# A change to a kernel

A Trainium2 kernel in raw Bass. Each change is traced through the code before it is run; then its result is given, and at the end why.

## The inputs

From the reference program:

~~~python
D_MODEL = 1024
BATCH = 1
SEQ = 512
DEPTH = 1
SSD_EXPAND = 2
D_INNER = SSD_EXPAND * D_MODEL
SSD_HEAD_DIM = 64
SSD_HEADS = D_INNER // SSD_HEAD_DIM
SSD_GROUPS = 8
SSD_STATE = 128
SSD_CONV = 5
SSD_CHUNK = 128
CONV_DIM = D_INNER + 2 * SSD_GROUPS * SSD_STATE
ATTN_HEAD_DIM = 64
ATTN_Q_HEADS = D_MODEL // ATTN_HEAD_DIM
ATTN_KV_HEADS = 4
ATTN_WIDTH = ATTN_Q_HEADS * ATTN_HEAD_DIM
KV_WIDTH = ATTN_KV_HEADS * ATTN_HEAD_DIM
WINDOW = 128
BLOCK = 128
N_BUCKETS = 32
MAX_DISTANCE = 128
D_FF = 4 * D_MODEL
EPS = 1e-6
IN_SPLITS = (D_INNER, CONV_DIM, 2 * SSD_HEADS, ATTN_WIDTH, KV_WIDTH, KV_WIDTH, 2 * D_MODEL)
N_IN = sum(IN_SPLITS)
DEPTH_2 = 2
N_A_LAYERS = DEPTH_2 // 2
N_B_LAYERS = DEPTH_2 - N_A_LAYERS
CHUNK = 128
A_WIDTH = 2 * D_MODEL
A_GROUPS = 8
A_GROUP_CH = A_WIDTH // A_GROUPS
HEAD_DIM = 64
N_Q_HEADS = D_MODEL // HEAD_DIM
N_KV_HEADS = 4
Q_PER_KV = N_Q_HEADS // N_KV_HEADS
B_WIDTH = N_Q_HEADS * HEAD_DIM
KV_WIDTH_2 = N_KV_HEADS * HEAD_DIM
def setup_inputs(seed=0):
    out = dict(first_inputs(seed))
    for name, value in second_inputs(seed + 1).items():
        if name != "x":
            out[name + "_2"] = value
    return out
def setup_inputs(seed=0):
    import zlib
    import numpy as np
    out = dict(_drawn_inputs(seed))
    spreads = {}
    factors = {'attn_sink': 8.0, 'a_ln_g_2': 3.626, 'a_ln_b_2': 8.0}
    for name, (base, spread) in spreads.items():
        noise = np.random.default_rng([zlib.crc32(name.encode()), seed]).standard_normal(out[name].shape)
        drawn = base * np.exp(spread * noise) if base else spread * noise
        out[name] = __import__('jax').numpy.asarray(drawn.astype(out[name].dtype))
    for name, factor in factors.items():
        out[name] = (out[name] * factor).astype(out[name].dtype)
    return out
~~~

## The kernel

This version passes the check below. Parts that the changes do not touch are left out, as marked.

~~~python
from contextlib import ExitStack
import math
import numpy as np
import concourse.bass as bass
from concourse import mybir
F32 = mybir.dt.float32
FR = mybir.dt.float32r
ALU = mybir.AluOpType
ACT = mybir.ActivationFunctionType
AX = mybir.AxisListType
P = 128
TOK = 512
NT = TOK // P
# ... lines 14 to 17 left out
G = 8
R = 4
HP = 64
GW = R * HP
NH = G * R
# ... lines 23 to 29 left out
PC = {}
# ... lines 31 to 34 left out
    PC[_name] = _n
    _n += _w
NPAR = _n
C_ID, C_U, C_L, C_SLOPE = 0, 128, 256, 384
NCONST = 400
class Chain:
    def __init__(self, eng, sem):
        self.eng, self.sem, self.n, self.i, self.n0, self.per = eng, sem, 0, None, 0, 0
# ... lines 43 to 47 left out
    def count(self, ins):
        self.n += 1
        ins.then_inc(self.sem, 1)
# ... lines 51 to 54 left out
        self.i, self.per, self.n0 = i, per, self.n
# ... lines 56 to 58 left out
def two_blocks(nc, d, out):
    ctx = ExitStack()
    with ctx:
        map_start = (nc.sbuf_base + 31) // 32 * 32
        def at(name, offset, shape, dt=F32):
            return nc.alloc_sbuf_tensor_at(name, shape, dt, offset=map_start + offset)
        def sem(name):
            return ctx.enter_context(nc.semaphore(name))
        KB = 1024
        A0, B0, W0, RAW0, X0, R0, C0 = 0, 32 * KB, 96 * KB, 128 * KB, 144 * KB, 160 * KB, 198 * KB
# ... lines 69 to 75 left out
        par = at("par", C0 + 1600, [P, NPAR])
# ... lines 77 to 79 left out
        cs_sb = at("cs_sb", c_at + 1 * KB, [P, NT, 64])
        e_cs = at("e_cs", c_at + 2 * KB, [P, NT, 64])
        e_st = at("e_st", c_at + 3 * KB, [P, NT, 64])
        dec = at("dec", c_at + 4 * KB, [P, 2, 2, NH])
        small = at("small", c_at + 4 * KB + 512, [P, 80])
        ssq = at("ssq", c_at + 5 * KB - 192, [P, NT * G])
        assert c_at + 5 * KB - 192 + 128 <= 212863
        ident = const[:, C_ID:C_ID + P]
        mask_u = const[:, C_U:C_U + P]
        mask_l = const[:, C_L:C_L + P]
        def col(name, i, n=1):
            return par[:, PC[name] + i:PC[name] + i + n]
        xn0 = at("xn0", B0, [P, NT, DM])
        junk0 = at("junk0", B0 + 16 * KB, [P, DM])
        wdt_raw = at("wdt_raw", B0 + 20 * KB, [P, KT, 64])
# ... lines 95 to 101 stand in the diff
        ones = at("ones", B0 + 41 * KB, [P, P])
        dt_t = at("dt_t", B0 + 42 * KB, [64, TOK])
        y_all = at("y_all", X0, [P, NT, DI])
        x_tok = at("x_tok", B0, [P, NT, GW])
# ... lines 106 to 109 left out
        dmat = [at(f"dmat{h}", B0 + (20 + 4 * h) * KB, [P, 2, TOK]) for h in range(R)]
# ... lines 111 to 114 left out
        u_raw = at("u_raw", R0 + 16 * KB, [P, 4, TOK])
        u_acc = at("u_acc", R0 + 24 * KB, [P, 4, TOK])
        e_buf = [at("e_buf0", R0 + 32 * KB, [P, TOK]), at("e_buf1", R0 + 34 * KB, [P, TOK])]
# ... lines 118 to 153 left out
        wsT = at("wsT", R0 + 32 * KB, [P, G, P])
        junk2 = at("junk2", B0, [P, DI])
        ws_cur = at("ws_cur", R0 + 36 * KB, [P, 2, P])
        class Spare:
            def __init__(self, name, hi, lo):
                self.tiles_hi = [at(f"{name}_hi{k}", o, [P, NCOL], FR) for k, o in enumerate(hi)]
                self.tiles_lo = [at(f"{name}_lo{k}", o, [P, NCOL], FR) for k, o in enumerate(lo)]
# ... lines 161 to 163 left out
                return self.tiles_lo[k][:, :] if k < len(self.tiles_lo) else w_lo[:, k, :]
        NSP = 6
        spare1 = Spare("spare1", [B0 + (16 + 2 * k) * KB for k in range(KT)], [B0 + (48 + 2 * k) * KB for k in range(NSP)])
        spare2 = Spare("spare2", [B0 + 2 * k * KB for k in range(KT)], [B0 + o * KB for o in (34, 36, 38, 42, 44, 46)])
# ... lines 168 to 174 stand in the diff
        lo_done = sem("lo_done")
        step_done = sem("step_done")
        bank_full = sem("bank_full")
        bank_free = sem("bank_free")
        def one_up(count):
            return count + 1
        def load_quarter(eng, p, q):
            if isinstance(p, int):
                src = d["w_stream"][p, q]
            else:
                src = d["w_stream"][bass.ds(p, 1), q].rearrange("o p n -> p (o n)")
            eng.dma_start(raw[:, 2 * q:2 * q + 2, :].rearrange("p k n -> p (k n)"), src) \
               .then_inc(raw_landed[q], 16)
        def make_hi(eng, p, k, first=False):
# ... lines 189 to 192 left out
            eng.activation(w_hi[:, k, :], raw[:, k, :], ACT.Copy).then_inc(hi_done, 1)
        def make_lo(eng, p, k):
            eng.wait_ge(hi_done, p * 8 + k + 1)
            eng.tensor_tensor(w_lo[:, k, :], raw[:, k, :], w_hi[:, k, :].bitcast(F32),
                              ALU.subtract).then_inc(lo_done, 1)
        def spare_hi(eng, spare, p, k):
            if k % 2 == 0:
                eng.wait_ge(raw_landed[k // 2], (p + 1) * 16)
            eng.activation(spare.hi(k), raw[:, k, :], ACT.Copy).then_inc(hi_done, 1)
        def spare_lo(eng, spare, p, k):
# ... lines 203 to 205 left out
            eng.tensor_tensor(spare.lo(k), raw[:, k, :], spare.hi(k).bitcast(F32), ALU.subtract).then_inc(lo_done, 1)
        def next_hi(eng, p, k):
# ... lines 208 to 210 left out
            eng.activation(w_hi[:, k, :], raw[:, k, :], ACT.Copy).then_inc(hi_done, 1)
        def main_step(eng, p, k, act_hi, act_lo, feature_major, og, first=True, last=True, free_wait=True,
                      before=None, after=None):
            eng.wait_ge(lo_done, p * 8 + k + 1)
            for m in range(4):
                if first and k == 0 and free_wait:
                    eng.wait_ge(bank_free, (og - 1) * 4 + m + 1)
# ... lines 218 to 233 left out
        def part_step(eng, p, k, act_hi, act_lo, feature_major, og, part, first=True, last=True, spare=None):
# ... lines 235 to 239 left out
            for m in range(4) if feature_major else part:
                if first and k == 0 and not (feature_major and part[0]):
                    eng.wait_ge(bank_free, (og - 1) * 4 + m + 1)
# ... lines 243 to 249 left out
                for n, (lhs, rhs) in enumerate(passes):
                    mm = eng.matmul(out, lhs, rhs, start=(first and k == 0 and n == 0), stop=(last and k == KT - 1 and n == 2))
# ... lines 252 to 254 left out
                elif last and k == KT - 1 and (end or not feature_major):
# ... lines 256 to 260 left out
                eng.wait_ge(step_done, p * 8 + 8)
        x_landed = [sem(f"x_landed{m}") for m in range(NT)]
        par_landed, const_landed, wdt_landed = sem("par_landed"), sem("const_landed"), sem("wdt_landed")
        rel_landed = sem("rel_landed")
# ... lines 265 to 271 stand in the diff
            def __init__(self, name, src, outs, tiles=KT, src_col=0, banks=(0, 1)):
                self.src, self.outs, self.tiles, self.src_col, self.banks = src, outs, tiles, src_col, banks
                self.turned, self.hi, self.ready = sem(name + "_turned"), sem(name + "_hi"), sem(name + "_ready")
            def pe(self, eng, ks=None, norm=None):
                for k in ks if ks is not None else range(self.tiles):
# ... lines 277 to 279 left out
                    for m in range(NT):
# ... lines 281 to 283 left out
                        t = eng.transpose(b[:, m * P:m * P + P], self.src[:, m, c:c + P], ident)
                    t.then_inc(self.turned, 1)
            def act(self, eng, ks=None):
                for k in ks if ks is not None else range(self.tiles):
                    eng.wait_ge(self.turned, k + 1)
                    for gain, hi, lo in self.outs:
                        eng.activation(hi(k), ab[self.banks[k % 2]][:, :], ACT.Copy, scale=gain(k)).then_inc(self.hi, 1)
            def dve(self, eng, ks=None):
                for k in ks if ks is not None else range(self.tiles):
                    eng.wait_ge(self.hi, (k + 1) * len(self.outs))
                    for gain, hi, lo in self.outs:
                        eng.scalar_tensor_tensor(lo(k), ab[self.banks[k % 2]][:, :], gain(k), hi(k).bitcast(F32),
                                                 ALU.mult, ALU.subtract).then_inc(self.ready, 1)
        HALVES = ((0, 1), (2, 3))
        class HalfOperand:
# ... lines 299 to 303 left out
            def at(self, i):
                return i % KT, slice(i // KT * 2 * P, i // KT * 2 * P + 2 * P)
# ... lines 306 to 314 left out
            def act(self, eng, i):
                k, t = self.at(i)
                eng.wait_ge(self.turned, i + 1)
                for gain, hi, lo in self.outs:
                    eng.activation(hi(k)[:, t], self.bank(i)[:, 0:2 * P], ACT.Copy, scale=gain(k)).then_inc(self.hi, 1)
            def dve(self, eng, i):
                k, t = self.at(i)
                eng.wait_ge(self.hi, (i + 1) * len(self.outs))
                for gain, hi, lo in self.outs:
                    eng.scalar_tensor_tensor(lo(k)[:, t], self.bank(i)[:, 0:2 * P], gain(k), hi(k)[:, t].bitcast(F32),
                                             ALU.mult, ALU.subtract).then_inc(self.ready, 1)
# ... lines 326 to 330 left out
        class RowNorm:
# ... lines 332 to 361 left out
            def pool(self, eng):
                eng.wait_ge(norm_ms, self.i + 1)
                v = small[:, self.s:self.s + NT]
                eng.tensor_tensor(v, v, minus_half.broadcast_to((P, NT)), ALU.pow).then_inc(norm_rs, 1)
# ... lines 366 to 374 left out
        class Residual:
# ... lines 376 to 379 left out
            def dve_take(self, eng, n, add=False, og=None, p=None, ms=range(NT)):
                og = self.og + n if og is None else og
                p = self.p + (n + 1) * self.np - 1 if p is None else p
                for m in ms:
                    wait_full(eng, p, og, m)
                    f = fb[:, m, n * NCOL:(n + 1) * NCOL]
                    if add:
                        eng.tensor_tensor(f, f, mb[m][:, :], ALU.add).then_inc(bank_free, 1)
                    else:
                        eng.tensor_copy(f, mb[m][:, :]).then_inc(bank_free, 1)
            def act_sq(self, eng, n, og=None, ms=range(NT)):
                og = self.og + n if og is None else og
                for m in ms:
                    i = n * NT + m
                    eng.wait_ge(bank_free, og * 4 + m + 1)
# ... lines 395 to 418 left out
        def row_bcast(ap, off, n):
            return bass.AP(ap.tensor, off, [[0, P], [1, n]])
        norm0 = RowNorm(0, xn0, junk0, 4)
        op0 = NormOperand("op0", xn0, [to_a(lambda k: col("pre_mix", k))])
# ... lines 423 to 444 stand in the diff
            return v.unsqueeze(3).broadcast_to((P, cn, R, HP))
        NORMED = G - 2
        def norm_group(eng, g):
            y = y_all[:, :, g * GW:(g + 1) * GW]
            f = ssq[:, g * NT:(g + 1) * NT].unsqueeze(2).broadcast_to((P, NT, GW))
# ... lines 450 to 457 stand in the diff
            b = ab[2 + bank]
            for c in range(NT):
                cs = slice(c * P, c * P + P)
                if part == 1:
                    x = eng.matmul(b[:, cs], u_acc[:, 2, cs], c_st[:, cs], start=True, stop=True)
# ... lines 463 to 477 stand in the diff
                    x = eng.matmul(ab[c // 2][:, (c % 2) * GW + r * HP:(c % 2) * GW + r * HP + HP],
# ... lines 479 to 485 stand in the diff
            eng.wait_ge(aux_free[bank], g * 5 + (3, 4, 4)[i])
            for n in (2 * i, 2 * i + 1):
                c, dr = OFF[n]
                h = c - 1 if dr == 0 else 2 - c
                x = eng.matmul(ab[2 + bank][:, (n % 2) * GW:(n % 2) * GW + GW], c_st[:, c * P:c * P + P], hst[:, h, dr, :],
                               start=True, stop=True)
            x.then_inc(off_full, 1)
# ... lines 493 to 497 left out
        class Attention:
# ... lines 499 to 506 left out
            def act_take_kv(self, eng, p, og):
                for m in range(4):
                    wait_full(eng, p, og, m)
                    dst = kt_sb[:, m, :] if m < 2 else vt_sb[:, m - 2, :]
                    eng.activation(dst, mb[m][:, :], ACT.Copy).then_inc(bank_free, 1)
            def pe_turn_v(self, eng, og):
                for j in range(2):
                    eng.wait_ge(bank_free, og * 4 + 3 + j)
# ... lines 515 to 517 left out
            def act_v(self, eng):
                for j in range(2):
                    eng.wait_ge(v_turned, self.b + j + 1)
                    eng.activation(v_sb[:, :, j * P:j * P + P], ab[j][:, :].rearrange("p (c n) -> p c n", c=NT),
                                   ACT.Copy).then_inc(v_in, 1)
            def act_take_k(self, eng, j):
                eng.wait_ge(logits, one_up(j * 32 + self.b * 32))
                for half in range(2):
                    rows = slice(half * HP, half * HP + HP)
                    for to in (half, 1 - half):
                        eng.activation(self.k_hh[half][to * HP:to * HP + HP, :],
                                       kt_sb[rows, bass.ds(j, 1), :].rearrange("p o n -> p (o n)"), ACT.Copy).then_inc(k_hi, 1)
            def dve_take_k(self, eng, j):
                for half in range(2):
                    rows = slice(half * HP, half * HP + HP)
                    eng.wait_ge(k_hi, j * 4 + (self.b * 4 + 2 * half + 2))
                    for to in (half, 1 - half):
                        eng.tensor_tensor(self.k_ll[half][to * HP:to * HP + HP, :], kt_sb[rows, bass.ds(j, 1), :].rearrange("p o n -> p (o n)"),
                                          self.k_hh[half][rows, :].bitcast(F32), ALU.subtract).then_inc(k_lo, 1)
            def act_take_q(self, eng, j, p, og):
                for m in range(4):
                    wait_full(eng, p, og, m)
                    for half in range(2):
                        rows = slice(half * HP, half * HP + HP)
                        eng.activation(self.q_hl[half][rows, m, :], mb[m][rows, :], ACT.Copy, scale=0.125).then_inc(q_hi, 1)
            def dve_take_q(self, eng, j):
                for m in range(4):
# ... lines 545 to 549 left out
                    lo.then_inc(bank_free, 1)
            def pe_logits(self, eng, j, t, c, og):
                half, r = t // 4, t % 4
                if t < 4 and c == 0:
                    eng.wait_ge(bank_free, og * 4 + (t + 1))
# ... lines 555 to 612 left out
            def act_exp(self, eng, j, t, cs):
# ... lines 614 to 620 left out
                for c in cs:
                    eng.activation(pr[t % 2][:, c, 0:self.w], lg[t % 2][:, c, 0:self.w], ACT.Exp,
                                   bias=small[:, ng + c:ng + c + 1],
                                   accum_out=small[:, sm + c:sm + c + 1]).then_inc(exp_done, 1)
                if NT - 1 in cs:
                    eng.activation(small[:, 44 + 4 * (t % 2):48 + 4 * (t % 2)], small[:, ng:ng + NT], ACT.Exp,
                                   bias=self.sink_col(j, t)).then_inc(sink_exp, 1)
# ... lines 628 to 718 left out
        def dve_turn(dve, ch, res, norm, op, **take):
# ... lines 720 to 722 left out
            def scale(m):
# ... lines 724 to 820 left out
        def _(pool):
# ... lines 822 to 833 left out
            def ssd_pool(gp, half):
                g = gp * 2 + half
                for dr in range(2):
                    pool.wait_ge(xdt_done, g * 2 + dr + 1)
                    pool.tensor_tensor(xw[:, dr].rearrange("p c (r q) -> p c r q", r=R), xdt[:, dr].rearrange("p c (r q) -> p c r q", r=R),
                                       per_head(e_st, 0, NT, dr, g), ALU.mult).then_inc(xw_done, 1)
# ... lines 840 to 854 left out
            pool.tensor_tensor(f, f, minus_half.broadcast_to((P, NORMED * NT)), ALU.pow).then_inc(y_rs, 1)
# ... lines 856 to 860 left out
            pool.tensor_tensor(f, f, minus_half.broadcast_to((P, (G - NORMED) * NT)), ALU.pow).then_inc(y_rs, 1)
# ... lines 862 to 871 left out
            pool.tensor_tensor(v, v, minus_half.broadcast_to((P, NT)), ALU.pow).then_inc(v_rs, 1)
# ... lines 873 to 882 left out
        def _(act):
# ... lines 884 to 887 left out
            def load(dst, src, signal):
                act.dma_start(dst, src).then_inc(signal, 16)
# ... lines 890 to 900 left out
            act.activation(wdt_hi[:, :, :], wdt_raw[:, :, :], ACT.Copy).then_inc(dt_w_hi, 1)
# ... lines 902 to 904 left out
            act.wait_ge(dt_pe, 1)
            act.activation(dt_t[:, :], ab[2][0:64, :], ACT.Copy).then_inc(dt_act, 1)
            act.wait_ge(dt_dve, 1)
            act.activation(sp_t[2][:, :, :], sp_t[1][:, :, :], ACT.Exp, scale=-1.0).then_inc(dt_act, 1)
            act.activation(sp_t[7][:, 0, :], col("a_log", 0, 64), ACT.Exp).then_inc(dt_act, 1)
            hi(1, range(0, 5))
            act.wait_ge(dt_pe, 3)
            act.activation(cs_sb[:, :, :].rearrange("p c h -> p (c h)"), ab[1][:, 0:256], ACT.Copy).then_inc(dt_act, 1)
            act.wait_ge(dt_act, 4)
            act.activation(e_cs[:, :, :], cs_sb[:, :, :], ACT.Exp).then_inc(dt_act, 1)
            tot = ab[0][:, 0:256].rearrange("p (c h) -> p c h", h=64)
            for step in range(2):
                for dr in range(2):
                    c = 1 + step if dr == 0 else 2 - step
                    act.activation(dec[:, step, dr, :], tot[:, c, dr * NH:(dr + 1) * NH], ACT.Exp).then_inc(dt_act, 1)
# ... lines 920 to 927 stand in the diff
            def take_x(p):
# ... lines 929 to 934 stand in the diff
                act.activation(c_st[:, :] if m == 3 else u_acc[:, m, :], u_acc[:, m, :], ACT.Silu).then_inc(silu_done, 1)
            def take_turned(g, part):
                act.wait_ge(turned, g * 4 + part + 1)
                if part == 0:
                    act.activation(b_tok[:, :, :].rearrange("p c n -> p (c n)"), ab[2][:, :], ACT.Copy).then_inc(aux_free[0], 1)
                else:
                    t = part - 2
# ... lines 942 to 960 stand in the diff
                def slots(a, b):
                    for s in range(a, b):
                        q = half * 12 + s
# ... lines 964 to 988 stand in the diff
                        act.activation(sz[:, m, :], mb[m][:, :], ACT.Silu).then_inc(bank_free, 1)
                slots(7, 8)
                if not last:
                    silu(g + 1, 0)
                    act.wait_ge(off_full, g * 3 + 3)
                    silu(g + 1, 1)
# ... lines 995 to 1005 stand in the diff
                act.wait_ge(gated, g + 1)
                for c in range(NT):
                    if c:
                        act.wait_ge(y_sq, g * 4 + c)
                    act.activation(sq_t[:, :], y_group(g)[:, c, :], ACT.Square,
                                   accum_out=ssq[:, bass.ds(g * NT + c, 1)]).then_inc(y_sq, 1)
            with act.Fori(0, 3) as gp:
                ssd_act(gp, 0)
# ... lines 1014 to 1019 stand in the diff
                op_y.act(act, [k + 2])
            hi(P_SSD + 2, [6, 7])
            hi(P_SSD + 3, [0, 1])
# ... lines 1023 to 1025 left out
            with act.Fori(0, 2) as j:
                act.wait_ge(step_done, 8 * P_QG)
                act.wait_ge(biased, one_up(j * 32))
                act.wait_ge(rel_stored, 16)
                act.dma_start(bias8[:, :, :], rel_bias(j)).then_inc(bias_landed, 16)
                act.wait_ge(bank_free, j * 8 + 4 * O_QG)
# ... lines 1032 to 1038 left out
                for m in range(4):
                    act.wait_ge(bank_free, j * 8 + (4 * (O_QG + 1) + m + 1))
                    act.activation(gt[:, m, :], gt[:, m, :], ACT.Tanh, scale=0.5).then_inc(g_tanh, 1)
            for n in range(2):
                if n == 0:
                    act.wait_ge(bank_free, 4 * O_GA)
                    load_bgate(2)
                    hi(P_GA + 1)
                if n == 0:
                    act.wait_ge(bank_free, 4 * (O_GA + 1))
# ... lines 1049 to 1055 left out
                for m in range(4):
                    act.wait_ge(bank_free, 4 * (O_GA + n) + m + 1)
                    c = slice(n * NCOL, (n + 1) * NCOL)
                    act.activation(ga[:, m, c], ga[:, m, c], ACT.Tanh, scale=0.5).then_inc(ga_tanh, 1)
# ... lines 1060 to 1070 left out
            for h in range(2):
                base, ob = P_MLP + 8 * h, O_MLP + 6 * h
                hi(base + 1, range(7) if h else [6])
                with act.Fori(0, 4) as i:
                    for m in range(4):
                        wait_full(act, i + base, i + ob, m)
                        act.wait_ge(f_ready, one_up(i * 4 + 16 * h))
                        act.activation(relu[:, m, :], mb[m][:, :], ACT.Relu).then_inc(bank_free, 1)
                    make_hi(act, i + (base + 1), 7)
                    for m in range(4):
                        act.wait_ge(f_sq, i * 4 + (16 * h + m + 1))
                        act.activation(f_hi[:, bass.ds(i * 4 + m, 1), :].rearrange("p o t -> p (o t)"), relu[:, m, :], ACT.Copy).then_inc(f_act, 1)
# ... lines 1083 to 1099 left out
            for n in range(4):
                for m in range(4):
                    wait_full(act, P_V + n, O_V + n, m)
                    act.activation(vv[:, m, n * NCOL:(n + 1) * NCOL], mb[m][:, :], ACT.Gelu_apprx_tanh,
                                   accum_out=small[:, 64 + n * 4 + m:65 + n * 4 + m]).then_inc(bank_free, 1)
# ... lines 1105 to 1151 left out
            with act.Fori(0, 2) as j:
# ... lines 1153 to 1158 left out
                for m in range(4):
                    act.wait_ge(bank_free, j * 8 + (4 * (O_QZ + 1) + m + 1))
                    act.wait_ge(z_gate, one_up(j * 4))
                    act.activation(gt[:, m, :], mix[:, m, bass.ds(j * NCOL, NCOL)], ACT.Tanh, scale=0.5).then_inc(z_tanh, 1)
# ... lines 1163 to 1169 left out
        def _(pe):
            def panel(p, og, operand, feature_major, ready=None, first=True, last=True, free_wait=True, aux=None, k_off=0):
                for k in range(KT):
# ... lines 1173 to 1175 left out
                    main_step(pe, p, k, h, l, feature_major, og, first, last, free_wait)
# ... lines 1177 to 1206 left out
            x.then_inc(dt_pe, 1)
            def dt_under(k):
                if k == 0:
                    pe.wait_ge(dt_act, 1)
                    for c in range(NT):
                        x = pe.transpose(ab[3][:, c * 64:c * 64 + 64], dt_t[:, c * P:c * P + P], ident[0:64, 0:64])
                    x.then_inc(dt_pe, 1)
                elif k == 5:
                    pe.wait_ge(dt_dve, 2)
                    for c in range(NT):
                        pe.matmul(ab[1][:, c * 64:c * 64 + NH], mask_u, sp_t[5][:, c, 0:NH], start=True, stop=True)
                        pe.matmul(ab[1][:, c * 64 + NH:c * 64 + 64], mask_l, sp_t[5][:, c, NH:64], start=True, stop=True)
                    pe.wait_ge(ones_set, 2)
                    pe.matmul(ab[0][:, 0:256], ones[:, :], sp_t[5][:, :, :].rearrange("p c h -> p (c h)"), start=True, stop=True).then_inc(dt_pe, 1)
                elif k == 7:
                    pe.wait_ge(dt_act, 4)
                    for c in range(NT):
                        x = pe.transpose(ab[2][0:64, c * P:c * P + P], cs_sb[:, c, :], ident)
                    x.then_inc(dt_pe, 1)
                    pe.wait_ge(rel_landed, 32)
# ... lines 1227 to 1242 stand in the diff
                last = isinstance(gp, int) and half == 1
                for s in range(12):
                    q = half * 12 + s
                    p = gp * 3 + (P_Z + q // 8)
# ... lines 1247 to 1258 stand in the diff
            ssd_pe(3, 0)
            ssd_pe(3, 1)
            def fo(k):
                return f_hi[:, k, :], f_lo[:, k, :]
# ... lines 1263 to 1265 left out
            pe.wait_ge(gated, G)
# ... lines 1267 to 1376 left out
        def _(dve):
# ... lines 1378 to 1383 left out
            bias = par[:, PC["dt_bias"]:PC["dt_bias"] + 64].unsqueeze(1).broadcast_to((P, NT, 64))
            dve.wait_ge(dt_pe, 2)
            ch(dve.tensor_tensor(t[0], ab[3][:, 0:256].rearrange("p (c h) -> p c h", h=64), bias, ALU.add))
            dve.scalar_tensor_tensor(t[1], t[0], -1.0, t[0], ALU.mult, ALU.max).then_inc(dt_dve, 1)
            dve.wait_ge(dt_act, 3)
# ... lines 1389 to 1396 left out
            ch(dve.tensor_scalar(t[4], t[4], 2.0, None, ALU.mult))
            ch(dve.scalar_tensor_tensor(dt_sb[:, :, :], t[0], 0.0, t[4], ALU.max, ALU.add))
            a_row = sp_t[7][:, 0, :].unsqueeze(1).broadcast_to((P, NT, 64))
# ... lines 1400 to 1407 stand in the diff
                def tap(m, k):
# ... lines 1409 to 1417 stand in the diff
                    for m in two:
                        ch.wait(0 if k == 4 and m == two[1] else 1)
                        acc = u_acc[:, m, o0:o1_]
                        ins = dve.scalar_tensor_tensor(acc, u_raw[:, m, i0:i0 + o1_ - o0], tap(m, k), acc, ALU.mult, ALU.add)
                        if k == 4:
                            ins.then_inc(conv_done, 1)
                        else:
                            ch.count(ins)
            def mask_cb(g):
                dve.wait_ge(turned, g * 4 + 2)
                for dr, mask in enumerate((mask_u, mask_l)):
                    i = dve.tensor_tensor(cb_m[:, dr, :].rearrange("p (c l) -> p c l", c=NT), ab[3][:, :].rearrange("p (c l) -> p c l", c=NT),
                                          mask.unsqueeze(1).broadcast_to((P, NT, P)), ALU.mult)
                    if dr:
# ... lines 1432 to 1450 stand in the diff
                def take_states(i):
                    dve.wait_ge(states_full, g * 3 + (i + 1))
                    bank = ab[2 + i % 2]
                    h = hst[:, i]
                    if i == 0:
                        dve.tensor_copy(h.rearrange("p a n -> p (a n)"), bank[:, :]).then_inc(aux_free[0], 1)
                        dve.wait_ge(aux_free[0], g * 5 + 3)
                        return
                    dd = dec[:, i - 1, :, bass.ds(g * R, R)].unsqueeze(3).broadcast_to((P, 2, R, HP))
                    ch(dve.tensor_tensor(h.rearrange("p a (r q) -> p a r q", r=R), hst[:, i - 1].rearrange("p a (r q) -> p a r q", r=R), dd, ALU.mult))
                    h = h.rearrange("p a n -> p (a n)")
                    dve.tensor_tensor(h, h, bank[:, :], ALU.add).then_inc(aux_free[i % 2], 1)
                    dve.wait_ge(aux_free[i % 2], g * 5 + (3 + i // 2))
                def take_off(i):
                    bank = (i + 1) % 2
                    dve.wait_ge(off_full, g * 3 + (i + 1))
                    for n in (2 * i, 2 * i + 1):
                        c, dr = OFF[n]
                        b = ab[2 + bank][:, (n % 2) * GW:(n % 2) * GW + GW].rearrange("p (r q) -> p r q", r=R)
                        ec = e_cs[:, c, bass.ds(g * R + dr * NH, R)].unsqueeze(2).broadcast_to((P, R, HP))
                        ins = dve.tensor_tensor(off_t[:, n % 2, :].rearrange("p (r q) -> p r q", r=R), b, ec, ALU.mult)
                        if n % 2:
                            ins.then_inc(aux_free[bank], 1)
                            dve.wait_ge(aux_free[bank], g * 5 + (4, 5, 5)[i])
# ... lines 1475 to 1479 left out
                        y = y_group(g)[:, OFF[n][0], :]
                        ch(dve.tensor_tensor(y, y, off_t[:, n % 2, :], ALU.add))
                dve.wait_ge(aux_free[0], g * 5 + 2)
                dve.wait_ge(aux_free[1], g * 5 + 2)
# ... lines 1484 to 1506 stand in the diff
                    y2 = y_group(g)[:, 2 * t2:2 * t2 + 2, :]
                    ch(dve.tensor_tensor(y2, y2, ab[t2][:, :].rearrange("p (c n) -> p c n", c=2), ALU.add))
                dve.wait_ge(bank_free, gp * 12 + (4 * O_Z + 4))
# ... lines 1510 to 1516 stand in the diff
                ssd_group(gp, 1)
                ch.leave(3)
            def group_ms(g0, g1):
                dve.wait_ge(y_sq, 4 * g1)
# ... lines 1521 to 1525 left out
            group_ms(NORMED, G)
# ... lines 1527 to 1529 left out
            for g in range(NORMED, G):
                norm_group(dve, g)
            op_y.dve(dve, range(4, 16))
            for n in range(2):
                for m in range(NT):
                    wait_full(dve, P_SSD + 2 * n + 1, O_SSD + n, m)
                    dve.tensor_copy(mix[:, m, n * NCOL:(n + 1) * NCOL], mb[m][:, :]).then_inc(bank_free, 1)
            dve.wait_ge(bank_free, 4 * (O_SSD + 2))
# ... lines 1538 to 1541 left out
            with dve.Fori(0, 2) as j:
# ... lines 1543 to 1548 left out
                for m in range(NT):
                    wait_full(dve, j * 2 + (P_QG + 1), j * 2 + (O_QG + 1), m)
                    dve.tensor_tensor(gt[:, m, :], mb[m][:, :], bgate[:, :], ALU.add).then_inc(bank_free, 1)
# ... lines 1552 to 1558 left out
            for n in range(2):
                dve.wait_ge(bg_landed, 16 * (3 + n))
                for m in range(NT):
                    wait_full(dve, P_GA + n, O_GA + n, m)
                    dve.tensor_tensor(ga[:, m, n * NCOL:(n + 1) * NCOL], mb[m][:, :], bgate[:, :], ALU.add).then_inc(bank_free, 1)
                if n == 0:
                    op_o1.dve(dve)
            for n in range(2):
                for m in range(NT):
# ... lines 1568 to 1572 left out
                    dve.scalar_tensor_tensor(gt[:, m, :], ga[:, m, c], 1.0, mb[m][:, :], ALU.add, ALU.mult).then_inc(bank_free, 1)
                    dve.wait_ge(bank_free, 4 * (O_AO + n) + m + 1)
# ... lines 1575 to 1580 left out
            for h in range(2):
                base, ob = P_MLP + 8 * h, O_MLP + 6 * h
                with dve.Fori(0, 4) as i:
                    for m in range(4):
                        dve.wait_ge(bank_free, i * 4 + (4 * ob + m + 1))
                        dve.tensor_tensor(relu[:, m, :], relu[:, m, :], relu[:, m, :], ALU.mult).then_inc(f_sq, 1)
                    for m in range(4):
                        dve.wait_ge(f_act, i * 4 + (16 * h + m + 1))
                        tile = bass.ds(i * 4 + m, 1)
                        dve.tensor_tensor(f_lo[:, tile, :].rearrange("p o t -> p (o t)"), relu[:, m, :],
                                          f_hi[:, tile, :].rearrange("p o t -> p (o t)").bitcast(F32), ALU.subtract).then_inc(f_ready, 1)
# ... lines 1592 to 1595 left out
            dve.wait_ge(bank_free, 4 * (O_V + 4))
# ... lines 1597 to 1606 left out
            for m in range(NT):
                row = vv[:, m, :]
# ... lines 1609 to 1687 left out
    def add(m, rows=0):
# ... lines 1689 to 1740 left out
def packed_params(w):
    par = np.zeros((P, NPAR), np.float32)
# ... lines 1743 to 1777 left out
~~~

## The check

Each version is built for the chip and then run in the instruction-level simulator with its race detector on. The run must end, and the outputs must be finite and agree with the reference within bounds. A version can fail by a data race, a semaphore race, a deadlock, NaN or inf, wrong values, a read of memory that it has not written, or a refusal by the build. The simulator fills memory that was never written with NaN and refuses most reads of bytes that still belong to an earlier tile.

## Change 1, to the kernel above

~~~diff
--- before.py
+++ after.py
@@ -95,7 +95,9 @@
         wdt_hi = at("wdt_hi", B0 + 22 * KB, [P, KT, 64], FR)
         wdt_lo = at("wdt_lo", B0 + 24 * KB, [P, KT, 64], FR)
         sp_t = [at(f"sp_t{i}", B0 + (26 + i) * KB, [P, NT, 64]) for i in range(8)]
-        cst_sb = at("cst_sb", B0 + 60 * KB, [64, TOK])
+        cs_hl = at("cs_hl", B0 + 60 * KB, [P, TOK], FR)
+        pick = at("pick", B0 + 63 * KB, [P, 64])
+        picked = at("picked", B0 + 63 * KB + 256, [P, 2, 2, R], FR)
         rel_lhs = at("rel_lhs", B0 + 36 * KB, [33, NQ])
         rel_hot = at("rel_hot", B0 + 37 * KB, [33, TOK])
         rel_row = at("rel_row", B0 + 58 * KB, [NQ, TOK])
@@ -168,7 +170,6 @@
         spare3 = Spare("spare3", [B0 + o * KB for o in (36, 38, 44, 46, 52, 54, 60, 62)], [R0 + (26 + 2 * k) * KB for k in range(NSP)])
         mb = [ctx.enter_context(nc.psum_tensor(f"main{m}", [P, 512], F32)) for m in range(4)]
         ab = [ctx.enter_context(nc.psum_tensor(f"aux{m}", [P, 512], F32)) for m in range(4)]
-        cs_dram = nc.dram_tensor("cs_rows", (2, G, R, TOK), F32, kind="Internal").ap()
         rel_dram = nc.dram_tensor("rel_rows", (NQ, P * TOK), F32, kind="Internal").ap()
         raw_landed = [sem(f"raw_landed{q}") for q in range(4)]
         hi_done = sem("hi_done")
@@ -265,7 +266,7 @@
         dt_w_hi, dt_w_lo = sem("dt_w_hi"), sem("dt_w_lo")
         dt_act, dt_dve, dt_pe = sem("dt_act"), sem("dt_dve"), sem("dt_pe")
         ones_set = sem("ones_set")
-        cs_stored, rel_stored = sem("cs_stored"), sem("rel_stored")
+        rel_stored = sem("rel_stored")
         rel_pe, rel_dve = sem("rel_pe"), sem("rel_dve")
         dve_chain, act_chain = sem("dve_chain"), sem("act_chain")
         class NormOperand:
@@ -423,22 +424,15 @@
         conv_done, silu_done = sem("conv_done"), sem("silu_done")
         turned = sem("turned")
         aux_free = [sem("aux2_free"), sem("aux3_free")]
-        decay_landed = [sem(f"decay_landed{h}") for h in range(R)]
         xdt_done, xw_done, skip_done = sem("xdt_done"), sem("xw_done"), sem("skip_done")
         arg_done, decay_done, t_done = sem("arg_done"), sem("decay_done"), sem("t_done")
+        centred, arg_full, arg_in, pick_set = sem("centred"), sem("arg_full"), sem("arg_in"), sem("pick_set")
         states_full = sem("states_full")
         y_full, off_full, gated = sem("y_full"), sem("off_full"), sem("gated")
         y_sq, y_ms, y_rs, y_normed = sem("y_sq"), sem("y_ms"), sem("y_rs"), sem("y_normed")
         op_y = NormOperand("op_y", y_all, [(lambda k: col("ssd_norm", k), lambda k: f_hi[:, k, :], lambda k: f_lo[:, k, :])], tiles=16)
         TILES = [2, 3, 0, 1]
         OFF = [(0, 1), (3, 0), (1, 0), (1, 1), (2, 0), (2, 1)]
-        def load_decay(eng, g, r):
-            if isinstance(g, int):
-                src = bass.AP(cs_dram.tensor, (g * R + r) * TOK, [[0, P], [NH * TOK, 2], [1, TOK]])
-            else:
-                row = cs_dram[:, bass.ds(g, 1), r, :]
-                src = bass.AP(row.tensor, row.offset, [[0, P], [NH * TOK, 2], [1, TOK]])
-            eng.dma_start(dmat[r][:, :, :], src).then_inc(decay_landed[r], 16)
         def per_head(arr, c0, cn, dr, g):
             v = arr[:, c0:c0 + cn, dr * NH:dr * NH + NH]
             v = v[:, :, bass.ds(g * R, R)]
@@ -450,8 +444,19 @@
             eng.tensor_tensor(y, y, f, ALU.mult).then_inc(y_normed, 1)
         def y_group(g):
             return y_all[:, :, bass.ds(g * GW, GW)]
-        def pe_turn(eng, g, part):
+        def pe_arg(eng, g, r, half):
+            if r == 0:
+                eng.wait_ge(pick_set, g + 1)
+            if not (isinstance(g, int) and g == 0 and r == 0):
+                for b in range(2):
+                    eng.wait_ge(aux_free[b], g * 5 + r)
+            for dr in range(2):
+                one_row = picked[:, half, dr, r:r + 1].broadcast_to((P, P))
+                x = eng.matmul(ab[2 + dr][:, :], one_row, cs_hl[:, :], start=True, stop=True)
+            x.then_inc(arg_full, 1)
+        def pe_turn(eng, g, part, half):
             bank = part % 2
+            eng.wait_ge(arg_done, g * 4 + (part // 2 + 1))
             if not (isinstance(g, int) and g == 0 and part < 2):
                 eng.wait_ge(aux_free[bank], g * 5 + part // 2)
             eng.wait_ge(silu_done, g * 4 + part + 1)
@@ -463,15 +468,16 @@
                 else:
                     x = eng.transpose(b[:, cs], u_acc[:, (2, None, 0, 1)[part], cs], ident)
             x.then_inc(turned, 1)
-        def pe_states(eng, g, i):
+        def pe_states(eng, g, i, half):
             if i == 0:
                 eng.wait_ge(xw_done, g * 2 + 2)
+            eng.wait_ge(arg_done, g * 4 + (3 + i // 2))
             eng.wait_ge(aux_free[i % 2], g * 5 + (2 + i // 2))
             for dr in range(2):
                 c = i if dr == 0 else 3 - i
                 x = eng.matmul(ab[2 + i % 2][:, dr * GW:(dr + 1) * GW], b_tok[:, c, :], xw[:, dr, c, :], start=True, stop=True)
             x.then_inc(states_full, 1)
-        def pe_y(eng, g, r):
+        def pe_y(eng, g, r, half):
             eng.wait_ge(t_done, g * 4 + r + 1)
             for c in range(NT):
                 for dr in range(2):
@@ -479,7 +485,7 @@
                                    dmat[r][:, dr, c * P:c * P + P], xdt[:, dr, c, r * HP:r * HP + HP],
                                    start=(dr == 0), stop=(dr == 1))
             x.then_inc(y_full, 1)
-        def pe_off(eng, g, i):
+        def pe_off(eng, g, i, half):
             bank = (i + 1) % 2
             if i == 0:
                 eng.wait_ge(aux_free[0], g * 5 + 4)
@@ -920,8 +926,8 @@
             hi(1, range(5, KT))
             act.wait_ge(dt_dve, 3)
             act.activation(e_st[:, :, :], sp_t[6][:, :, :], ACT.Exp).then_inc(dt_act, 1)
-            act.wait_ge(dt_dve, 4)
-            act.dma_start(cs_dram.rearrange("a g r t -> (a g r) t"), cst_sb[:, :]).then_inc(cs_stored, 16)
+            act.wait_ge(dt_pe, 4)
+            act.activation(cs_hl[0:64, :], ab[2][0:64, :], ACT.Copy).then_inc(dt_act, 1)
             act.wait_ge(rel_dve, 1)
             act.dma_start(rel_dram.rearrange("h (i t) -> h i t", t=TOK),
                           rel_row[:, :].unsqueeze(1).broadcast_to((NQ, P, TOK))).then_inc(rel_stored, 16)
@@ -929,6 +935,23 @@
                 for m in range(4):
                     wait_full(act, p, p, m)
                     act.activation(u_raw[:, m, :], mb[m][:, :], ACT.Copy).then_inc(bank_free, 1)
+            def centre(g, taken, pair):
+                two = TILES[2 * pair:2 * pair + 2]
+                act.wait_ge(bank_free, taken + (max(two) + 1))
+                for m in two:
+                    act.activation(u_acc[:, m, :], u_raw[:, m, :], ACT.Identity, bias=par[:, bass.ds(g * 4 + (PC["conv_b"] + m), 1)],
+                                   scale=par[:, bass.ds(g * 20 + (PC["conv_w"] + m * 5 + 2), 1)]).then_inc(centred, 1)
+            def take_arg(g, r):
+                act.wait_ge(arg_full, g * 4 + (r + 1))
+                if not (isinstance(g, int) and g == 0 and r < 2):
+                    act.wait_ge(t_done, g * 4 + (r - 1))
+                for c in range(NT):
+                    cs = slice(c * P, c * P + P)
+                    x = act.activation(e_buf[r % 2][:, cs], ab[2][:, cs], ACT.Identity, bias=cs_sb[:, c, bass.ds(g * R + r, 1)])
+                x.then_inc(arg_in, 1)
+            def decay_exp(g, r):
+                act.wait_ge(arg_done, g * 4 + (r + 1))
+                act.activation(e_buf[r % 2][:, :], e_buf[r % 2][:, :], ACT.Exp).then_inc(decay_done, 1)
             def silu(g, n):
                 m = TILES[n]
                 act.wait_ge(conv_done, g * 4 + n + 1)
@@ -942,19 +965,22 @@
                     act.wait_ge(skip_done, g)
                     act.activation(x_tok[:, :, t * P:(t + 1) * P], ab[2 + t][:, :].rearrange("p (c n) -> p c n", c=NT), ACT.Copy).then_inc(aux_free[t], 1)
             take_x(0)
+            centre(0, 0, 0)
+            centre(0, 0, 1)
             hi(2, range(0, 3))
+            take_arg(0, 0)
             for n in range(4):
                 silu(0, n)
             hi(2, range(3, 6))
-            act.wait_ge(cs_stored, 16)
-            for r in range(R):
-                load_decay(act, 0, r)
             take_turned(0, 0)
+            take_arg(0, 1)
             hi(2, range(6, 7))
             take_turned(0, 2)
             take_turned(0, 3)
             take_x(1)
             hi(2, [7])
+            decay_exp(0, 0)
+            decay_exp(0, 1)
             def ssd_act(gp, half):
                 g = gp * 2 + half
                 last = isinstance(gp, int) and half == 1
@@ -964,25 +990,27 @@
                         if isinstance(gp, int) and q >= 16:
                             break
                         make_hi(act, gp * 3 + (P_Z + 1 + q // 8), q % 8)
-                def decay_exp(r):
-                    act.wait_ge(arg_done, g * 4 + r + 1)
-                    act.activation(e_buf[r % 2][:, :], e_buf[r % 2][:, :], ACT.Exp).then_inc(decay_done, 1)
-                decay_exp(0)
-                decay_exp(1)
-                slots(0, 4 - half)
+                slots(0, 2)
+                take_arg(g, 2)
+                slots(2, 3)
+                decay_exp(g, 2)
+                slots(3, 4 - half)
                 if half == 1:
                     if last:
                         att1.act_take_kv(act, P_KV, O_KV)
                     else:
                         take_x(gp * 3 + (P_Z + 1))
                     slots(3, 4)
-                decay_exp(2)
-                decay_exp(3)
-                slots(4, 7)
+                taken = gp * 12 + (4, 12)[half]
                 if not last:
-                    for r in range(R):
-                        act.wait_ge(y_full, g * 4 + (r + 1))
-                        load_decay(act, g + 1, r)
+                    centre(g + 1, taken, 0)
+                slots(4, 5)
+                take_arg(g, 3)
+                slots(5, 6)
+                decay_exp(g, 3)
+                if not last:
+                    centre(g + 1, taken, 1)
+                slots(6, 7)
                 if half == 0:
                     for m in range(4):
                         wait_full(act, gp * 3 + P_Z, gp * 3 + O_Z, m)
@@ -995,11 +1023,15 @@
                     slots(8, 9)
                     silu(g + 1, 2)
                     silu(g + 1, 3)
+                    take_arg(g + 1, 0)
                     slots(9, 10)
                     take_turned(g + 1, 0)
                     slots(10, 11)
+                    take_arg(g + 1, 1)
                     if half == 1:
                         take_x(gp * 3 + (P_Z + 2))
+                    decay_exp(g + 1, 0)
+                    decay_exp(g + 1, 1)
                     slots(11, 12)
                     take_turned(g + 1, 2)
                     take_turned(g + 1, 3)
@@ -1014,6 +1046,7 @@
                 ssd_act(gp, 1)
             ssd_act(3, 0)
             ssd_act(3, 1)
+            act.wait_ge(rel_stored, 16)
             op_y.act(act, [0, 1])
             for k in range(14):
                 hi(P_SSD + 1 + k // 8, [k % 8])
@@ -1227,16 +1260,19 @@
                     pe.matmul(ab[3][0:NQ, :], rel_lhs[:, :], rel_hot[:, :], start=True, stop=True).then_inc(rel_pe, 1)
             panel(0, 0, ao, True, free_wait=False, aux=dt_under)
             def turn_first(k):
+                if k == 3:
+                    pe.wait_ge(dt_dve, 6)
+                    pe.wait_ge(rel_dve, 1)
+                    pe.wait_ge(dt_act, 11)
+                    pe_arg(pe, 0, 0, 0)
                 if k == 4:
-                    pe.wait_ge(dt_dve, 4)
-                    pe.wait_ge(rel_dve, 1)
-                    pe.wait_ge(dt_act, 10)
-                    pe_turn(pe, 0, 0)
-                    pe_turn(pe, 0, 1)
+                    pe_turn(pe, 0, 0, 0)
+                    pe_turn(pe, 0, 1, 0)
                 if k == 5:
-                    pe_turn(pe, 0, 2)
+                    pe_arg(pe, 0, 1, 0)
                 if k == 6:
-                    pe_turn(pe, 0, 3)
+                    pe_turn(pe, 0, 2, 0)
+                    pe_turn(pe, 0, 3, 0)
             panel(1, 1, ao, True, aux=turn_first)
             def ssd_pe(gp, half):
                 g = gp * 2 + half
@@ -1247,12 +1283,13 @@
                     if not (isinstance(gp, int) and q >= 16):
                         h, l = ao(q % 8)
                         main_step(pe, p, q % 8, h, l, q >= 8, p)
-                    for f, i in {2: ((pe_states, 0), (pe_states, 1)), 3: ((pe_y, 0),), 4: ((pe_y, 1), (pe_states, 2)), 5: ((pe_y, 2),),
-                                 6: ((pe_y, 3), (pe_off, 0)), 7: ((pe_off, 1), (pe_off, 2))}.get(s, ()):
-                        f(pe, g, i)
+                    for f, i in {1: ((pe_arg, 2),), 2: ((pe_states, 0), (pe_states, 1)), 3: ((pe_y, 0),), 4: ((pe_y, 1), (pe_arg, 3)),
+                                 5: ((pe_states, 2), (pe_y, 2)), 6: ((pe_y, 3), (pe_off, 0)), 7: ((pe_off, 1), (pe_off, 2))}.get(s, ()):
+                        f(pe, g, i, half)
                     if not last:
-                        for i in {9: (0, 1), 11: (2, 3)}.get(s, ()):
-                            pe_turn(pe, g + 1, i)
+                        for f, i in {8: ((pe_arg, 0),), 9: ((pe_turn, 0), (pe_turn, 1)), 10: ((pe_arg, 1),),
+                                     11: ((pe_turn, 2), (pe_turn, 3))}.get(s, ()):
+                            f(pe, g + 1, i, 1 - half)
             with pe.Fori(0, 3) as gp:
                 ssd_pe(gp, 0)
                 ssd_pe(gp, 1)
@@ -1400,8 +1437,14 @@
             dve.scalar_tensor_tensor(t[5], dt_sb[:, :, :], -1.0, a_row, ALU.mult, ALU.mult).then_inc(dt_dve, 1)
             dve.wait_ge(dt_act, 9)
             dve.tensor_tensor(t[6], ab[0][:, 0:256].rearrange("p (c h) -> p c h", h=64), cs_sb[:, :, :], ALU.subtract).then_inc(dt_dve, 1)
-            dve.wait_ge(dt_pe, 4)
-            dve.tensor_copy(cst_sb[:, :], ab[2][0:64, :]).then_inc(dt_dve, 1)
+            dve.tensor_tensor(pick[:, :], ident[:, 0:64], ident[:, 64:P], ALU.add).then_inc(dt_dve, 1)
+            dve.wait_ge(dt_dve, 4)
+            def pick_rows(g, half):
+                dve.tensor_copy(picked[:, half], pick[:, :].rearrange("p (a h) -> p a h", a=2)[:, :, bass.ds(g * R, R)]).then_inc(pick_set, 1)
+            pick_rows(0, 0)
+            dve.wait_ge(dt_act, 11)
+            dve.tensor_tensor(cs_hl[64:P, :], ab[2][0:64, :], cs_hl[0:64, :].bitcast(F32), ALU.subtract).then_inc(dt_dve, 1)
+            dve.tensor_scalar(cs_sb[:, :, :], cs_sb[:, :, :], -1.0, None, ALU.mult).then_inc(dt_dve, 1)
             dve.wait_ge(rel_pe, 1)
             dve.tensor_copy(rel_row[:, :], ab[3][0:NQ, :]).then_inc(rel_dve, 1)
             def conv(g, taken, pair):
@@ -1409,9 +1452,7 @@
                     return par[:, bass.ds(g * 20 + (PC["conv_w"] + m * 5 + k), 1)]
                 two = TILES[2 * pair:2 * pair + 2]
                 dve.wait_ge(bank_free, taken + (max(two) + 1))
-                for m in two:
-                    ch.count(dve.tensor_scalar(u_acc[:, m, :], u_raw[:, m, :], tap(m, 2), par[:, bass.ds(g * 4 + (PC["conv_b"] + m), 1)],
-                                               ALU.mult, ALU.add))
+                dve.wait_ge(centred, g * 4 + (2 * pair + 2))
                 for k in (0, 1, 3, 4):
                     s = k - 2
                     o0, o1_, i0 = max(0, -s), TOK - max(0, s), max(0, s)
@@ -1432,19 +1473,21 @@
                         i.then_inc(aux_free[1], 1)
                     else:
                         ch(i)
+            def arg_min(g, r):
+                dve.wait_ge(arg_in, g * 4 + (r + 1))
+                for c in range(NT):
+                    e = e_buf[r % 2][:, c * P:c * P + P]
+                    x = dve.scalar_tensor_tensor(e, ab[3][:, c * P:c * P + P], cs_sb[:, c, bass.ds(g * R + (NH + r), 1)], e,
+                                                 ALU.add, ALU.min)
+                x.then_inc(arg_done, 1)
             conv(0, 0, 0)
             conv(0, 0, 1)
+            arg_min(0, 0)
             mask_cb(0)
+            arg_min(0, 1)
             def ssd_group(gp, half):
                 g = gp * 2 + half
                 last = isinstance(gp, int) and half == 1
-                def decay(r):
-                    dm = dmat[r][:, :, :].rearrange("p a (c l) -> p a c l", c=NT)
-                    dve.wait_ge(decay_landed[r], g * 16 + 16)
-                    for dr in range(2):
-                        cs = cs_sb[:, :, bass.ds(g * R + (dr * NH + r), 1)].broadcast_to((P, NT, P))
-                        ch(dve.tensor_tensor(dm[:, dr], dm[:, dr], cs, ALU.subtract))
-                    dve.tensor_tensor(e_buf[r % 2][:, :], dmat[r][:, 0, :], dmat[r][:, 1, :], ALU.min).then_inc(arg_done, 1)
                 def weigh(r):
                     dve.wait_ge(decay_done, g * 4 + r + 1)
                     dve.tensor_tensor(dmat[r][:, :, :], cb_m[:, :, :], e_buf[r % 2][:, :].unsqueeze(1).broadcast_to((P, 2, TOK)), ALU.mult).then_inc(t_done, 1)
@@ -1484,23 +1527,24 @@
                 for dr in range(2):
                     dve.tensor_tensor(xdt[:, dr].rearrange("p c (r q) -> p c r q", r=R), x_tok[:, :, :].rearrange("p c (r q) -> p c r q", r=R),
                                       per_head(dt_sb, 0, NT, dr, g), ALU.mult).then_inc(xdt_done, 1)
-                decay(0)
-                decay(1)
                 weigh(0)
+                if not last:
+                    pick_rows(g + 1, 1 - half)
+                arg_min(g, 2)
                 weigh(1)
-                decay(2)
-                decay(3)
                 take_states(0)
                 take_states(1)
+                arg_min(g, 3)
                 weigh(2)
+                take_states(2)
                 weigh(3)
-                take_states(2)
                 if not last:
                     conv(g + 1, gp * 12 + (4, 12)[half], 0)
                 for i in range(3):
                     take_off(i)
                 if not last:
                     conv(g + 1, gp * 12 + (4, 12)[half], 1)
+                    arg_min(g + 1, 0)
                 for t2 in range(2):
                     if t2 == 0:
                         dve.wait_ge(y_full, g * 4 + 4)
@@ -1510,7 +1554,8 @@
                 dve.tensor_tensor(y_group(g), y_group(g), sz[:, :, half * GW:(half + 1) * GW], ALU.mult).then_inc(gated, 1)
                 if not last:
                     mask_cb(g + 1)
-            per = len(TILES) * 4 + 1 + 2 * R + 2 + 3 + 6 + 2
+                    arg_min(g + 1, 1)
+            per = len(TILES) * 3 + 1 + 2 + 3 + 6 + 2
             with dve.Fori(0, 3) as gp:
                 ch.enter(gp, 2 * per)
                 ssd_group(gp, 0)
~~~

### Trace

**Step 1, the hunks in order.**
- Layout: `cst_sb` leaves. `cs_hl` (FR, B0+60..62 KB), `pick` (B0+63 KB, 256 B) and `picked` (64 B after it) arrive.
- `cs_dram` and `cs_stored` leave, as do `decay_landed` and `load_decay`. New semaphores are `centred`, `arg_full`, `arg_in`, `pick_set`.
- `pe_arg` is new and writes ab[2] and ab[3]. `pe_turn` and `pe_states` gain `arg_done` waits. All PE helpers gain a `half` argument.
- ACT prologue: `cs_hl[0:64]` replaces the store, at dt_act 11.
- ACT gains `centre` and `take_arg`, and `decay_exp` moves out of `ssd_act`; prologue and `ssd_act` are reordered; `rel_stored` is waited before `op_y`.
- PE: `turn_first` and the slot table of `ssd_pe` change.
- DVE: `pick`, `pick_rows`, the low half of `cs_hl`, negation of `cs_sb`, `arg_min`; `decay` leaves; `per` changes.

**Step 2, bytes.** `cs_hl` is 512×4 = 2048 B and ends at B0+62 KB. `pick` and `picked` end at B0+63 KB+320 B, below W0 = B0+64 KB. Lines 106-109 and 111-114 hold the other SSD buffers and are left out, so overlap with them cannot be tested here. `rel_row` ends at 60 KB, so it does not touch `cs_hl`.

**Step 3, prologue counts.** dt_act: dt_t 1, the two Exps 2 and 3, cs_sb 4, e_cs 5, four dec 9, e_st 10, cs_hl 11. dt_dve: t1 1, t5 2, t6 3, pick 4, low half 5, negation 6. PE waits for 6, 11 and `rel_dve` 1 before `pe_arg(0,0)`. Those cover both readers of ab[2] and the reader of ab[3].

**Step 4, does the negation overwrite a `cs_sb` still being read?** e_cs finished by dt_act 5. The PE transpose finished by dt_pe 4, which ACT waits for before dt_act 11, and DVE waits for 11. The t6 read precedes dt_dve 4, also waited. Later readers come through `arg_full`, behind dt_dve 6. Removing DVE's own `wait_ge(dt_pe, 4)` is covered by the same path.

**Step 5, arithmetic.** `pick` column c has ones at partitions c and 64+c. The matmul therefore gives hi+lo of row dr·32+g·4+r on every partition. `take_arg` adds −cs for dr 0, `arg_min` adds −cs at NH+r and takes the minimum: the removed formula. hi and lo are both written as FR, `picked` too. `centre` computes scale·x+bias with tap 2 and conv_b, as the removed `tensor_scalar` did.

**Step 6, operand rules.** `arg_min` has one PSUM tensor input, ab[3], plus SBUF. The low half reads ab[2] and SBUF at partition 0 and writes at 64; `dve_take_k` crosses halves in this way. The moving size is 512, one bank. The stationary operand has step 0. The Trainium skill's "TensorE: Matmul & The Clock Gate" bounds the column step for fast weight load only, on non-fp32 weights, and 0 is inside that range. `Identity` costs no table question: the skill's ScalarE page calls identity a filler in every set.

**Step 7, who holds ab[2] and ab[3]?** aux_free[0] per group: turned 0, turned 2, states 0, states 2, off 1. aux_free[1]: mask, turned 3, states 1, off 0, off 2. `pe_arg` r=0..3 waits for g·5+0,1,2,3 on both. Turns 0/1 wait for arg_done g·4+1, turns 2/3 for +2, states 0/1 for +3, states 2 for +4. Off 0 goes into ab[3] after arg 3: states 2 at s=5 has already waited arg_done g·4+4 on the PE. `arg_done` follows `arg_in`, so it releases both banks. No two engines meet in a bank.

**Step 8, e_buf, dmat and picked.** `take_arg(g,r)` waits t_done g·4+r−1, which is weigh r−2. At g=3, r=0 that is 11, weigh(2) of group 2, and the same e_buf[0]. dmat loses the `y_full` wait on ACT. DVE waits `y_full` g·4+4 at t2=0 before weighing g+1, which closes the reuse. `pick_rows(g+1, 1-half)` overwrites what group g−1 used; DVE has passed arg_in for (g−1, r=3), after those matmuls. pick_set is 1 at g=0 and g+2 after the next, as PE expects.

**Step 9, u_acc and u_raw.** Could `centre(g+1)` overwrite u_acc[2] while PE turns it? ACT took turned g·4+4 already. `centred` reaches g·4+2 and g·4+4 by pairs, matching `conv`. For half 0, `taken` = 12gp+4, the count before panel 1 is taken at gp=0; for half 1 it is 12 at gp=0, before panel 3's `take_x`. Chain: at k=0 the wait with lag 1 is harmless; 3 counted taps over 4 tiles give 12, so `len(TILES) * 3`, and the removed eight decay counts match dropping `2 * R`.

**Step 10, prologue deadlock.** PE at k=5 waits aux_free ≥ 1. ACT gives it after `hi(2, range(3, 6))`, which needs step 5 of panel 1. The old k=5 turn carried the identical wait on `aux_free[0]`, so the callback runs after the step. At k=6 turn 2 waits arg_done 2; ACT's `take_arg(0, 1)` stands before `hi(2, range(6, 7))`, and DVE's `mask_cb(0)` needs only turned 2. This closes.

**Step 11, loop deadlock, group g.** s=1 issues arg 2; ACT takes it after slots(0,2) once weigh(0) is done. s=2 states wait arg_done +3, met. s=4 arg 3 waits states 0/1 taken; DVE reaches them after weigh(1). ACT at slots(4,5) needs only main step 4. At half 1, `take_x` needs q=15, s=3, and precedes s=4. s=5: arg_min 3, then weigh(2), take_states(2), weigh(3), with decay_exp(3) before slots(6,7). s=8: arg 0 of g+1 after all offs; DVE's `arg_min(g+1,0)` follows conv pair 1, whose centre ran earlier. s=10: arg 1 waits for mask_cb, which turned 2 at s=9 feeds. s=11: `take_arg(g+1,1)` precedes `take_x`, so turns 2 and 3 obtain arg_done. In the last group (3,1), `last` drops every g+1 item on all three engines.

**Step 12, rel_row.** Its store used to precede other ACT-queue loads; the ordering now rests on `act.wait_ge(rel_stored, 16)` before `op_y`. Whether an SSD buffer covers B0+58..60 KB lies in left-out lines. The printed lines show none.

**Step 13, weighing.** No fault was found. The riskiest new access is PE reusing ab[2] and ab[3] around `pe_arg`, closed by the `arg_done` waits in `pe_turn` and `pe_states`. Remaining risk sits in unseen placements near B0+58..64 KB and in the step-0 stationary operand. The version is expected to pass.

Verdict before the run: it passes the check (chance of passing: 78 in 100).

### Result

The version passed the check. It also gave the right result on a Trainium2 chip.

## Why change 1 passed

A near version failed with a data race:

~~~text
RaceCondition: Single-core race (core 0)
WRITE(f_lo_138) without proper synchronization with prior op READ(rel_row_82) that updates rel_stored to 16, but this WRITE only waited on rel_stored >= 0. The prior op is SDMA packets on HWDGE queue of Activation (qActDynamicHW) engines 0,1,2,3,4,5,6,7,8,9,10,11,12,13,14,15 (#9 on engine 0).
Prior Instruction I-971 : ACT DMACopy wait:S[rel_dve]>=1 out=[dt.float32@rel_rows_set:[[512, 2048], [1, 1], [1, 512]]] in=[dt.float32@rel_row_82_set:[[512, 16], [0, 128], [1, 512]]] queue=qActDynamicHW mode=Copy oob_is_err=True cce_op=AluOpType.bypass single_packet=False ant_dge_precooked=False  update:S[rel_stored]+=16
[cut]
~~~

From that version to this one:

~~~diff
--- before.py
+++ after.py
@@ -1047,4 +1047,5 @@
             ssd_act(3, 0)
             ssd_act(3, 1)
+            act.wait_ge(rel_stored, 16)
             op_y.act(act, [0, 1])
             for k in range(14):
~~~

The easiest place to break is the `rel_row` store. It is an ACT-queue DMA, `act.dma_start(rel_dram.rearrange(...)).then_inc(rel_stored, 16)`, that still reads `rel_row` after issue. The message shows that `f_lo` shares those bytes.

In the kernel before the change, later `load_decay` DMAs used the same queue and DVE's `dve.wait_ge(decay_landed[r], g * 16 + 16)` came long before `f_lo` was written. That likely ordered the store's read, since the Trainium skill's DMA page says that when a later descriptor of one engine's queue completes, the earlier one has finished reading. The change removes those loads and waits. The other printed wait on `rel_stored` stands in the later `Fori(0, 2)` loop, after `op_y`.

`act.wait_ge(rel_stored, 16)` before `op_y.act(act, [0, 1])` restores the order. ACT then increments `op_y.hi`, and DVE's `eng.wait_ge(self.hi, ...)` precedes its `f_lo` writes.

The near version differs by that line alone. Its message names WRITE(f_lo) against READ(rel_row) and says the write "only waited on rel_stored >= 0". The rule, that a DMA's source may be overwritten by a compute instruction only once its reads are known to have finished, comes from the message; the skill's DMA page names the completion semaphore as the ordering a kernel author has.

The trace in hindsight. The forecast was right. Step 12 held the deciding point: the lost ordering through later ACT-queue loads, and the wait before `op_y` that replaces it. It looked for "an SSD buffer" over B0+58..60 KB and left that open. The message shows that the overlapping tile is `f_lo`, whose placement is not printed. Step 13 ranked the `ab[2]`/`ab[3]` reuse as riskiest instead.

Recounted and right: `dt_act` 11, `dt_dve` 6, five increments per group on each `aux_free`, `t_done` 11 at g=3, r=0, and 12 counted taps. Step 10 names only ACT's increment, while `pe_arg(0,1)` also needs `aux_free[1]` from `mask_cb(0)`, which needs only turned 2 and so closes.

The pass settles the doubts on placement and on the step-0 stationary operand; the chip result was right too.

To carry over. When a change removes DMAs and their waits, list each earlier DMA on the same queue whose completion was known only through them, and find the wait that now stands before its source bytes are reused.
